# A change to a kernel

A Trainium2 kernel in Tile for eight cores. Each change is traced through the code before it is run; then its result is given, and at the end why.

## The inputs

From the reference program:

~~~python
D_MODEL = 1024
BATCH = 1
SEQ = 1024
DEPTH = 1
PLE_DIM = 256
HG_WIDTH = 512
HG_HEADS = 4
HG_DK = HG_WIDTH // HG_HEADS
HG_CHUNK = 64
AT_WIDTH = D_MODEL - HG_WIDTH
AT_HEAD_DIM = 64
AT_Q_HEADS = AT_WIDTH // AT_HEAD_DIM
AT_KV_HEADS = 2
AT_GROUP = AT_Q_HEADS // AT_KV_HEADS
WINDOW = 128
D_FF = 2816
CONV_W = 3
EPS = 1e-6
MASK_VALUE = -1e30
LB_FLOOR = 1e-30
SPLIT_SIZES = [HG_WIDTH, HG_WIDTH, HG_WIDTH, HG_WIDTH, AT_WIDTH,
               AT_KV_HEADS * AT_HEAD_DIM, AT_KV_HEADS * AT_HEAD_DIM]
IN_WIDTH = sum(SPLIT_SIZES)
kernel_name = "hymba_style_hgrn2_swa_sink_convffn_ple"
_drawn_inputs = setup_float32
def setup_float32(seed: int = 0) -> dict:
    key = jax.random.key(0)
    ks = jax.random.split(key, 20)
    f32 = jnp.float32
    nrm = lambda k, shape, s: jax.random.normal(k, shape, f32) * s
    res_scale = (2.0 * DEPTH) ** -0.5
    return {
        "x": nrm(ks[0], (BATCH, SEQ, D_MODEL), 1.0),
        "p": nrm(ks[1], (DEPTH, BATCH, SEQ, PLE_DIM), 1.0),
        "g_mix": 1.0 + nrm(ks[2], (DEPTH, D_MODEL), 0.02),
        "w_in": nrm(ks[3], (DEPTH, D_MODEL, IN_WIDTH), D_MODEL ** -0.5),
        "lb_logits": nrm(ks[4], (DEPTH, HG_WIDTH), 0.1),
        "hg_norm_g": 1.0 + nrm(ks[5], (DEPTH, HG_WIDTH), 0.02),
        "attn_sinks": nrm(ks[6], (DEPTH, AT_Q_HEADS), 0.5),
        "w_out": nrm(ks[7], (DEPTH, D_MODEL, D_MODEL), D_MODEL ** -0.5 * res_scale),
        "g_ffn": 1.0 + nrm(ks[8], (DEPTH, D_MODEL), 0.02),
        "w_up": nrm(ks[9], (DEPTH, D_MODEL, 2 * D_FF), D_MODEL ** -0.5),
        "conv_w": nrm(ks[10], (DEPTH, CONV_W, D_FF), CONV_W ** -0.5),
        "conv_b": nrm(ks[11], (DEPTH, D_FF), 0.01),
        "w_down": nrm(ks[12], (DEPTH, D_FF, D_MODEL), D_FF ** -0.5 * res_scale),
        "g_ple": 1.0 + nrm(ks[13], (DEPTH, D_MODEL), 0.02),
        "w_ple_gate": nrm(ks[14], (DEPTH, D_MODEL, D_MODEL), D_MODEL ** -0.5),
        "w_ple_up": nrm(ks[15], (DEPTH, PLE_DIM, D_MODEL), PLE_DIM ** -0.5 * res_scale),
        "g_final": 1.0 + nrm(ks[16], (D_MODEL,), 0.02),
    }
def setup_float32(seed=0):
    import zlib
    import numpy as np
    out = dict(_drawn_inputs(seed))
    spreads = {}
    factors = {'g_mix': 8.0,
     'hg_norm_g': 28.605,
     'attn_sinks': 200.0,
     'g_ffn': 5.658,
     'conv_b': 33.57,
     'g_ple': 200.0,
     'g_final': 23.358,
     'w_ple_gate': 9.067}
    for name, (base, spread) in spreads.items():
        noise = np.random.default_rng([zlib.crc32(name.encode()), seed]).standard_normal(out[name].shape)
        drawn = base * np.exp(spread * noise) if base else spread * noise
        out[name] = __import__('jax').numpy.asarray(drawn.astype(out[name].dtype))
    for name, factor in factors.items():
        out[name] = (out[name] * factor).astype(out[name].dtype)
    return out
def setup_inputs():
    return {k: jnp.asarray(v).astype(jnp.bfloat16) for k, v in setup_float32(0).items()}
~~~

## The kernel

This version passes the check below. Parts that the changes do not touch are left out, as marked.

~~~python
from concourse import mybir
import concourse.bass as bass
from concourse.masks import make_identity
BF = mybir.dt.bfloat16
F32 = mybir.dt.float32
I32 = mybir.dt.int32
ALU = mybir.AluOpType
ACTF = mybir.ActivationFunctionType
AX = mybir.AxisListType
EPS = 1e-6
SIZES = (128, 128, 96)
WARM1 = 6
NEG = -1e30
GROUPS = [list(range(8))]
MESH = ("core_a", "core_b", "hbm")
def input_shard_spec():
    return {
        "p": (None, None, MESH, None),
        "w_down": (None, MESH, None),
        "conv_w": (None, None, MESH),
        "conv_b": (None, MESH),
    }
def kernel(tc, ins, outs):
    nc = tc.nc
    with (
        tc.sbuf_pool(name="wp", bufs=1) as wp,
        tc.sbuf_pool(name="cp", bufs=1) as cp,
        tc.sbuf_pool(name="sp", bufs=2) as sp,
        tc.psum_pool(name="ps", bufs=1) as psp,
        tc.manual_schedule(),
    ):
        body(tc, nc, ins, outs, wp, cp, sp, psp)
def body(tc, nc, ins, outs, wp, cp, sp, psp):
    V, A, P, T, SY = nc.vector, nc.scalar, nc.gpsimd, nc.tensor, nc.sync
    def bank(name, shape=(128, 512), dt=F32):
        return psp.tile(list(shape), dt, name=name, tag="b", bufs=5)
    def accbank(name, shape=(128, 512), dt=F32):
        return psp.tile(list(shape), dt, name=name, tag="acc", bufs=2)
    def big(i, name, shape=(128, 8, 512)):
        return cp.tile(list(shape), BF, name=name, tag=f"big{i}")
    def tile(name, shape, dt=F32, **kw):
        return cp.tile(list(shape), dt, name=name, **kw)
    x = ins["x"]
    w_in = ins["w_in"][0].rearrange("(k p) c -> p k c", p=128)
    wf, wq, wi, wg, waq = (big(i, n) for i, n in ((2, "wf"), (3, "wq"), (4, "wi"), (5, "wg"), (1, "waq")))
    wkv = wp.tile([128, 8, 256], BF, name="wkv", tag="w4")
    grow = tile("grow", (24, 128), BF)
    A.dma_start(out=wf[:, 0:4, :], in_=w_in[:, 0:4, 512:1024])
    for i, n in enumerate(("g_mix", "g_ffn", "g_ple")):
        A.dma_start(out=grow[i * 8:(i + 1) * 8, :], in_=ins[n][0].rearrange("(k p) -> k p", p=128))
    spid = SY.partition_id()
    xo = tile("xo", (128, 1024), BF, tag="t2e")
    xp = tile("xp", (128, 1024), BF, tag="t2d")
# ... lines 54 to 62 stand in the diff
    V.memset(wz[:], 0.0)
    dumm = tile("dumm", (128, 1))
# ... lines 65 to 71 stand in the diff
    make_identity(nc, ident[:])
    identf = tile("identf", (128, 128))
    V.tensor_copy(out=identf[:], in_=ident[:])
    si = tile("si", (128, 32), I32)
    ti = tile("ti", (128, 32), I32)
    P.iota(si[:], pattern=[[0, 32]], base=0, channel_multiplier=1)
# ... lines 78 to 83 stand in the diff
    V.tensor_single_scalar(si[:], si[:], 31, op=ALU.bitwise_and)
    V.tensor_tensor(out=xi[:], in0=si[:], in1=ti[:], op=ALU.bitwise_xor)
# ... lines 86 to 96 stand in the diff
            T.matmul(wb[:], lhsT=wz[:, 0:128], rhs=rhs, start=True, stop=True)
    junk = tile("junk", (128, 1024), BF)
    junk2 = tile("junk2", (128, 512), BF)
# ... lines 100 to 109 stand in the diff
    def transposed(src, name):
        tp = bank(name + "_tp", (128, 8, 128), BF)
# ... lines 112 to 122 stand in the diff
    uu = tile("uu", (128, 8, 256), BF, tag="t4c")
    ug = tile("ug", (128, 2, 8, 128), F32, tag="t8a")
# ... lines 125 to 176 stand in the diff
                T.matmul(ps[:, h, :], lhsT=w[:, k, h * 128:(h + 1) * 128], rhs=uu[:, k, 128:256],
                         start=(k == 0), stop=(k == 7))
    def projN(ps, w):
        for k in range(8):
            T.matmul(ps[:], lhsT=uu[:, k, 128:256], rhs=w[:, k, :], start=(k == 0), stop=(k == 7))
    LEV = (1, 2, 4, 8, 16, 32, 64)
    QAall = tile("QAall", (128, 8, 512), BF, tag="t8a")
    KCall = tile("KCall", (128, 8, 512), BF, tag="t8b")
# ... lines 185 to 207 stand in the diff
    q0b = tile("q0b", (128, 512), BF)
    V.tensor_tensor(out=q0b[:], in0=psq2, in1=sq[:], op=ALU.mult)
    V.tensor_tensor(out=QA[0], in0=q0b[:], in1=f[:], op=ALU.mult)
    psl = [bank("pslA", (128, 4, 4, 32)), None]
    def small_level(i, qt, kt):
        pa = psl[i // 4]
        for h in range(4):
            for b in range(4):
# ... lines 216 to 222 stand in the diff
        qo, qn, ko, kn = view(QA[i]), view(QA[i + 1]), view(KC[i]), view(KC[i + 1])
        tv = TT[m][:, 0:2 * nb].rearrange("p (n two) -> p n two", two=2)
        t0 = tv[:, :, 0].unsqueeze(2).to_broadcast([128, nb, m])
        t1 = tv[:, :, 1].unsqueeze(2).to_broadcast([128, nb, m])
        n0 = nb // 4
        V.tensor_tensor(out=qn[:, :, 1, :], in0=qo[:, :, 1, :], in1=t0, op=ALU.mult)
        V.tensor_tensor(out=kn[:, 0:n0, 0, :], in0=ko[:, 0:n0, 0, :], in1=t1[:, 0:n0], op=ALU.mult)
# ... lines 230 to 288 stand in the diff
                  in_=TT[128][:].unsqueeze(2).to_broadcast([128, 4, 2]))
    V.tensor_copy(out=sendb[:, :, 0:64], in_=pst[:].rearrange("p h (two v) -> p (h two) v", two=2))
    rec1 = tile("rec1", (128, 8, 33))
# ... lines 292 to 336 stand in the diff
    es = tile("es", (128, 8))
    rs = tile("rs", (128, 8))
    nsink = tile("nsink", (128, 8))
    V.tensor_scalar(out=nsink[:].rearrange("p (g h i) -> p g h i", g=2, h=2),
                    in0=sinkb[:].rearrange("p (g i h) -> p g h i", g=2, i=2), scalar1=-1.0, scalar2=None, op0=ALU.mult)
# ... lines 342 to 431 stand in the diff
    ua = [uab[:, 0], uab[:, 1], big(1, "ua2")[:]]
    h1Ts = tile("h1Ts", (128, 8, 128))
    h1 = tile("h1", (128, 1024))
    sqb = tile("sqb", (128, 8, 128), BF, tag="t2c")
    rball = tile("rball", (128, 8, 128), F32, tag="t4c")
    wd = [wp.tile([s, 1024], BF, name=f"wd{j}") for j, s in enumerate(SIZES)]
    wpu = wp.tile([128, 2, 1024], BF, name="wpu", tag="w4")
    wpg_v = ins["w_ple_gate"][0].rearrange("(k p) c -> p k c", p=128)
    wpg = [big(4 + o, f"wpg{o}", (128, 4, 1024)) for o in range(2)]
    gfin = tile("gfin", (128, 1024), BF, tag="t2d")
    with tc.collective(replica_groups=GROUPS, shared_outs=[uab[:], ua[2], rball[:]], sems=4) as cc:
        ns = []
        def ag(o, dst, src):
            ns.append(cc.remote_dma_broadcast_einops(dst, src, remote_sem=cc.sems[o], repeat="R p f -> S p R f"))
        d0 = 0
        for o, nk in enumerate(PC):
            for d in range(d0, d0 + nk):
                for k in range(4):
                    T.matmul(hT[d], lhsT=w_out[:, k, d * 128:(d + 1) * 128], rhs=yT[:, k, :],
                             start=False, stop=(k == 3 and d == d0 + nk - 1))
            src = hTb[o][:]
            V.tensor_tensor(out=u2[o][:], in0=src,
                            in1=gT[:, 8 + d0:8 + d0 + nk].unsqueeze(2).to_broadcast([128, nk, 128]), op=ALU.mult)
            A.activation(out=sqb[:, d0:d0 + nk, :], in_=src, func=ACTF.Square, scale=1.0 / 32.0)
            ag(o, ua[o], u2[o][:].rearrange("p k t -> p (k t)"))
# ... lines 457 to 483 stand in the diff
    for j, s in enumerate(SIZES):
        cps = accbank("cps", (128, 4), BF)
        T.transpose(cps[0:s, :], crow[:, j * 128:j * 128 + s], ident[0:4, 0:4])
        V.tensor_copy(out=cT[0:s, j, :], in_=cps[0:s, :])
    pTt = tile("pTt", (128, 2, 128), BF)
    tpp = accbank("tpp", (128, 2, 128), BF)
    for k in range(2):
        T.transpose(tpp[:, k, :], pin[:, k * 128:(k + 1) * 128], ident[:])
# ... lines 492 to 497 stand in the diff
        s = SIZES[j]
        for k in ks:
            o, i = KP[k]
            T.matmul(ps[:], lhsT=w[:, k, j * 128:j * 128 + s],
                     rhs=ua[o].rearrange("p r (i t) -> p r i t", t=128)[:, 4 * rh:4 * rh + 4, i, :],
                     start=(k == 0), stop=(k == 7))
    gls = {}
    gla = tile("gla", (128, 3, 512), F32, tag="t8b")
    def conv_gate(ps, j, rh):
        s, c = SIZES[j], 512 * rh
        V.tensor_tensor(out=apad[j][:, 2 + c:2 + c + 512], in0=ps[:], in1=rbf[0:s, c:c + 512], op=ALU.mult)
        cv = sp.tile([128, 512], F32, name="cv", tag="cc_")
        V.tensor_scalar(out=cv[0:s], in0=apad[j][:, 2 + c:514 + c], scalar1=cT[0:s, j, 2:3],
                        scalar2=cT[0:s, j, 3:4], op0=ALU.mult, op1=ALU.add)
        V.scalar_tensor_tensor(out=cv[0:s], in0=apad[j][:, 1 + c:513 + c], scalar=cT[0:s, j, 1:2],
                               in1=cv[0:s], op0=ALU.mult, op1=ALU.add)
# ... lines 514 to 530 stand in the diff
        ps = bank("psu", (SIZES[j], 512))
        up_mm(ps, wub, j, 0, range(8))
        gated(ps, j, 0)
    for j in range(3):
        ps = bank("psu", (SIZES[j], 512))
        up_mm(ps, wua, j, 1, range(8))
        conv_gate(ps, j, 1)
    for nh in range(2):
        ps = accbank("pspu")
        for k in range(2):
            T.matmul(ps[:], lhsT=pTt[:, k, :], rhs=wpu[:, k, nh * 512:(nh + 1) * 512], start=(k == 0), stop=(k == 1))
        A.copy(out=pu[:, nh * 512:(nh + 1) * 512], in_=ps[:])
    for j in range(3):
        ps = bank("psu", (SIZES[j], 512))
        up_mm(ps, wub, j, 1, range(8))
        gated(ps, j, 1)
    KT = (3, 2, 2, 1)
    K0 = (0, 3, 5, 7)
    hh = tile("hh", (128, 2, 1024), F32, tag="t8a")
    h2, hg3 = hh[:, 0], hh[:, 1]
    ssq = tile("ssq", (128, 4))
    pt_, rt_ = [], []
    for lst, o, nm in ((pt_, 2, "part"), (rt_, 0, "rec")):
        b0, b1 = (big(o + i, f"{nm}{i}", (128, 4096)) for i in range(2))
        for t, lo, nk in ((b0, 0, 3), (b1, 0, 2), (b1, 2048, 2), (b0, 3072, 1)):
            lst.append(t[:, lo:lo + 1024 * nk].rearrange("p (s f) -> p s f", s=8))
    part, rec = pt_, rt_
    u3 = tile("u3", (128, 8, 128), BF, tag="t2a")
# ... lines 559 to 565 stand in the diff
        for r in range(8):
            T.matmul(ps[:], lhsT=ident[:], rhs=rec[q][:, r, :], start=(r == 0), stop=(r == 7))
        V.tensor_tensor(out=h2[:, c], in0=ps[:], in1=h1[:, c], op=ALU.add)
        A.activation(out=junk[:, c], in_=h2[:, c], func=ACTF.Square, scale=1.0 / 32.0, accum_out=ssq[:, q:q + 1])
    def rtrans(q):
        n = KT[q]
        tp = bank("u3t", (128, n, 128))
        for i in range(n):
            k = K0[q] + i
            T.transpose(tp[:, i, :], h2[:, k * 128:(k + 1) * 128], identf[:])
        V.tensor_tensor(out=u3[:, K0[q]:K0[q] + n, :], in0=tp[:],
                        in1=gT[:, 16 + K0[q]:16 + K0[q] + n].unsqueeze(2).to_broadcast([128, n, 128]), op=ALU.mult)
    def rgate(q):
        for k in range(K0[q], K0[q] + KT[q]):
            for nh in range(2):
                T.matmul(gate[nh][:], lhsT=u3[:, k, :], rhs=wpg[k // 4][:, k % 4, nh * 512:(nh + 1) * 512],
                         start=(k == 0), stop=(k == 7))
    with tc.collective(replica_groups=GROUPS, shared_outs=[*rec], sems=4) as cc:
        ns = []
        for q in range(4):
            w = 128 * KT[q]
            per = 512 // w
            for i0 in range(0, 8, per):
                ps = bank("psd", (128, per, w))
                for i in range(per):
                    rb = i0 + i
                    for j in range(3):
                        T.matmul(ps[:, i, :], lhsT=hid[j][rb // 4][:, (rb % 4) * 128:(rb % 4 + 1) * 128],
                                 rhs=wd[j][:, K0[q] * 128:K0[q] * 128 + w], start=(j == 0), stop=(j == 2))
                (A.copy if (i0 // per) % 2 else V.tensor_copy)(out=part[q][:, i0:i0 + per, :], in_=ps[:])
            ns.append(cc.remote_dma_broadcast_einops(rec[q], part[q], remote_sem=cc.sems[q],
                                                     rearrange="R p S f -> S p R f"))
        for q in range(4):
            cc.wait_inc(cc.sems[q], ns[q], acquire=[rec[q]])
# ... lines 600 to 605 left out
        l3 = bank("l3", (128, 128))
        for r in range(8):
            T.matmul(l3[:], lhsT=rec[3][:, r, :], rhs=ident[:], start=(r == 0), stop=(r == 7))
        V.scalar_tensor_tensor(out=u3[:, 7, :], in0=l3[:], scalar=gT[:, 23:24], in1=h1g[:], op0=ALU.mult, op1=ALU.add)
# ... lines 610 to 614 left out
    def rstd_sum(parts, n, name):
        r = tile(name, (128, 1))
        V.tensor_scalar(out=r[:], in0=parts[:, 0:1], scalar1=parts[:, 1:2], scalar2=EPS, op0=ALU.add, op1=ALU.add)
        for i in range(2, n):
            V.tensor_tensor(out=r[:], in0=r[:], in1=parts[:, i:i + 1], op=ALU.add)
        P.tensor_tensor(out=r[:], in0=r[:], in1=mhalf[:, 0:1], op=ALU.pow)
# ... lines 621 to 625 left out
    hv = [slice(nh * 512, (nh + 1) * 512) for nh in range(2)]
    for c, nh in zip(hv, range(2)):
        A.activation(out=gt[:, c], in_=gate[nh][:], func=ACTF.Sigmoid, scale=r2[:, 0:1])
    for c, nh in zip(hv, range(2)):
        V.tensor_tensor(out=gt[:, c], in0=gt[:, c], in1=pu[:, c], op=ALU.mult)
        V.tensor_tensor(out=h3[:, c], in0=h2[:, c], in1=gt[:, c], op=ALU.add)
        A.activation(out=junk[:, c], in_=h3[:, c], func=ACTF.Square, scale=1.0 / 32.0, accum_out=ss3[:, nh:nh + 1])
        if nh == 0:
            P.tensor_tensor(out=hg3[:, c], in0=h3[:, c], in1=gfin[:, c], op=ALU.mult)
# ... lines 635 to 638 left out
    V.tensor_tensor(out=hg3[:, hv[1]], in0=h3[:, hv[1]], in1=gfin[:, hv[1]], op=ALU.mult)
    A.activation(out=fin[0], in_=hg3[:, hv[0]], func=ACTF.Copy, scale=r3[:, 0:1])
    V.tensor_scalar(out=fin[1], in0=hg3[:, hv[1]], scalar1=r3[:, 0:1], scalar2=None, op0=ALU.mult)
    out_v = outs[0][0].rearrange("(r p) d -> p r d", p=128)
    with tc.collective(replica_groups=GROUPS, shared_outs=[fa[0][:], fa[1][:]], sems=2) as cc:
        ns = []
        for o in range(2):
            ns.append(cc.remote_dma_broadcast_einops(fa[o][:], fin[o], remote_sem=cc.sems[o], repeat="R p f -> S p R f"))
        for o in range(2):
            cc.wait_inc(cc.sems[o], ns[o], acquire=[fa[o][:]])
            SY.dma_start(out=out_v[:, :, o * 512:(o + 1) * 512], in_=fa[o][:])
~~~

## The check

Each version is built for the chip and then run in the instruction-level simulator with its race detector on. The run must end, and the outputs must be finite and agree with the reference within bounds. A version can fail by a data race, a semaphore race, a deadlock, NaN or inf, wrong values, a read of memory that it has not written, or a refusal by the build. The simulator fills memory that was never written with NaN and refuses most reads of bytes that still belong to an earlier tile. Tile gives a tile its slot at its first write; tiles of one tag take their slots in the order in which the code first writes them, while other ready work may be reordered; a deadlock over slots is found when the kernel is built.

## Change 1, to the kernel above

~~~diff
--- before.py
+++ after.py
@@ -54,9 +54,6 @@
     SY.dma_start(out=xo[:], in_=x[0, bass.ds(spid * 128, 128), :])
     SY.dma_start(out=wf[:, 4:8, :], in_=w_in[:, 4:8, 512:1024])
     SY.dma_start(out=xp[:], in_=x[0, bass.ds(((spid + 7) % 8) * 128, 128), :])
-    SY.dma_start(out=wq[:], in_=w_in[:, :, 0:512])
-    SY.dma_start(out=wkv[:], in_=w_in[:, :, 2560:2816])
-    SY.dma_start(out=wi[:], in_=w_in[:, :, 1024:1536])
     tab = tile("tab", (128, 8, 8))
     cm = tile("cm", (128, 8))
     wz = tile("wz", (128, 512), BF)
@@ -65,7 +62,7 @@
     V.memset(dumm[:], 0.0)
     ones_f = tile("ones_f", (128, 128))
     V.memset(ones_f[:], 1.0)
-    ones_b = tile("ones_b", (128, 128), BF)
+    ones_b = tile("ones_b", (128, 1), BF)
     V.memset(ones_b[:], 1.0)
     A.activation(out=dumm[:], in_=dumm[:], func=ACTF.Sigmoid)
     ident = tile("ident", (128, 128), BF)
@@ -78,6 +75,28 @@
     P.iota(ti[:], pattern=[[1, 32]], base=0, channel_multiplier=0)
     mhalf = tile("mhalf", (128, 4))
     P.memset(mhalf[:], -0.5)
+    P.memset(tab[:], 1.0)
+    P.affine_select(out=tab[:], in_=tab[:], pattern=[[1, 8], [-1, 8]], compare_op=ALU.is_ge,
+                    fill=0.0, base=-1, channel_multiplier=0)
+    SY.dma_start(out=cm[:], in_=tab[:, bass.ds(spid, 1), :].rearrange("p a b -> p (a b)"))
+    SY.dma_start(out=wq[:], in_=w_in[:, :, 0:512])
+    SY.dma_start(out=wkv[:], in_=w_in[:, :, 2560:2816])
+    SY.dma_start(out=wi[:], in_=w_in[:, :, 1024:1536])
+    sinkb = tile("sinkb", (128, 8), BF)
+    SY.dma_start(out=sinkb[:], in_=ins["attn_sinks"][0:1, :].to_broadcast([128, 8]))
+    SY.dma_start(out=waq[:], in_=w_in[:, :, 2048:2560])
+    SY.dma_start(out=wg[:], in_=w_in[:, :, 1536:2048])
+    hgn = tile("hgn", (128, 512), BF)
+    SY.dma_start(out=hgn[:], in_=ins["hg_norm_g"][0:1, :].to_broadcast([128, 512]))
+    w_out = wp.tile([128, 8, 1024], BF, name="w_out")
+    wov = ins["w_out"][0].rearrange("(k p) c -> p k c", p=128)
+    SY.dma_start(out=w_out[:, 4:6, :], in_=wov[:, 4:6, :])
+    band = tile("band", (128, 256))
+    P.memset(band[:], 0.0)
+    P.affine_select(out=band[:, 0:128], in_=band[:, 0:128], pattern=[[1, 128]], compare_op=ALU.is_ge,
+                    fill=NEG, base=-1, channel_multiplier=-1)
+    P.affine_select(out=band[:, 128:256], in_=band[:, 128:256], pattern=[[-1, 128]], compare_op=ALU.is_ge,
+                    fill=NEG, base=0, channel_multiplier=1)
     xf = tile("xf", (128, 32))
     ge = tile("ge", (128, 32))
     xi = tile("xi", (128, 32), I32)
@@ -86,11 +105,11 @@
     V.tensor_tensor(out=ge[:], in0=ti[:], in1=si[:], op=ALU.is_ge)
     V.tensor_scalar(out=xf[:], in0=xi[:], scalar1=1.0, scalar2=None, op0=ALU.add)
     V.tensor_tensor(out=xf[:], in0=xf[:], in1=ge[:], op=ALU.mult)
-    msk = {}
-    for m in (0, 1, 2, 4, 8, 16):
-        msk[m] = tile(f"msk{m}", (128, 4, 32), I32)
-        V.tensor_scalar(out=msk[m][:], in0=xf[:].unsqueeze(1).to_broadcast([128, 4, 32]), scalar1=float(m + 1),
-                        scalar2=None, op0=ALU.is_ge)
+    geq = tile("geq", (128, 7, 32), BF)
+    for i, m in enumerate((0, 1, 2, 4, 8, 16, 32)):
+        V.tensor_scalar(out=geq[:, i], in0=xf[:], scalar1=float(m + 1), scalar2=None, op0=ALU.is_ge)
+    msk = tile("msk", (128, 6, 32), BF)
+    V.tensor_tensor(out=msk[:], in0=geq[:, 0:6], in1=geq[:, 1:7], op=ALU.subtract)
     def warm(n, rhs):
         wb = psp.tile([128, 512], F32, name="wb", tag="wb", bufs=1)
         for _ in range(n):
@@ -100,10 +119,12 @@
     warm(8, wz[:])
     def sumsq(src, name):
         ss = tile(name + "_ss", (128, 2))
-        r = tile(name + "_r", (128, 1))
         A.activation(out=junk[:, 0:512], in_=src[:, 0:512], func=ACTF.Square, scale=1.0 / 32.0, accum_out=ss[:, 0:1])
         V.scalar_tensor_tensor(out=junk2[:], in0=src[:, 512:1024], scalar=1.0 / 1024.0, in1=src[:, 512:1024],
                                op0=ALU.mult, op1=ALU.mult, accum_out=ss[:, 1:2])
+        return ss
+    def rstd(ss, name):
+        r = tile(name + "_r", (128, 1))
         V.tensor_scalar(out=r[:], in0=ss[:, 0:1], scalar1=ss[:, 1:2], scalar2=EPS, op0=ALU.add, op1=ALU.add)
         P.tensor_tensor(out=r[:], in0=r[:], in1=mhalf[:, 0:1], op=ALU.pow)
         return r
@@ -112,11 +133,13 @@
         for k in range(8):
             T.transpose(tp[:, k, :], src[:, k * 128:(k + 1) * 128], ident[:])
         return tp
-    def row_scale(r, name):
+    def row_scale_pe(r, name):
         dg = sp.tile([128, 128], F32, name=name + "_dg", tag="dg")
         V.tensor_scalar(out=dg[:], in0=identf[:], scalar1=r[:, 0:1], scalar2=None, op0=ALU.mult)
         rb = accbank(name + "_rb", (128, 128))
         T.matmul(rb[:], lhsT=ones_f[:], rhs=dg[:], start=True, stop=True)
+        return rb
+    def row_scale_sb(rb, name):
         rbs = sp.tile([128, 128], F32, name=name + "_rbs", tag="rbs")
         V.tensor_copy(out=rbs[:], in_=rb[:])
         return rbs
@@ -125,52 +148,27 @@
     def gained(tp, s):
         for k in range(8):
             A.activation(out=ug[:, s, k, :], in_=tp[:, k, :], func=ACTF.Copy, scale=gT[:, k:k + 1])
-    def scaled(rbs, s):
-        for o in (0, 4):
-            V.tensor_tensor(out=uu[:, o:o + 4, 128 * s:128 * s + 128], in0=ug[:, s, o:o + 4, :],
-                            in1=rbs[:].unsqueeze(1).to_broadcast([128, 4, 128]), op=ALU.mult)
+    def scaled(rbs, s, o):
+        V.tensor_tensor(out=uu[:, o:o + 4, 128 * s:128 * s + 128], in0=ug[:, s, o:o + 4, :],
+                        in1=rbs[:].unsqueeze(1).to_broadcast([128, 4, 128]), op=ALU.mult)
     gT = tile("gT", (128, 24))
     gps = accbank("gps", (128, 24), BF)
     T.transpose(gps[:], grow[:], ident[0:24, 0:24])
     V.tensor_copy(out=gT[:], in_=gps[:])
-    ro_ = sumsq(xo, "xo")
+    sso_ = sumsq(xo, "xo")
+    ro_ = rstd(sso_, "xo")
     xo_tp = transposed(xo, "xo")
     gained(xo_tp, 1)
     warm(3, wz[:])
-    rbso = row_scale(ro_, "xo")
+    rbo = row_scale_pe(ro_, "xo")
+    ssp_ = sumsq(xp, "xp")
+    rbso = row_scale_sb(rbo, "xo")
     warm(2, wz[:])
-    scaled(rbso, 1)
-    rp_ = sumsq(xp, "xp")
     xp_tp = transposed(xp, "xp")
+    scaled(rbso, 1, 0)
+    scaled(rbso, 1, 4)
+    rp_ = rstd(ssp_, "xp")
     gained(xp_tp, 0)
-    P.memset(tab[:], 1.0)
-    P.affine_select(out=tab[:], in_=tab[:], pattern=[[1, 8], [-1, 8]], compare_op=ALU.is_ge,
-                    fill=0.0, base=-1, channel_multiplier=0)
-    SY.dma_start(out=cm[:], in_=tab[:, bass.ds(spid, 1), :].rearrange("p a b -> p (a b)"))
-    sinkb = tile("sinkb", (128, 8), BF)
-    SY.dma_start(out=sinkb[:], in_=ins["attn_sinks"][0:1, :].to_broadcast([128, 8]))
-    SY.dma_start(out=waq[:], in_=w_in[:, :, 2048:2560])
-    hgn = tile("hgn", (128, 512), BF)
-    SY.dma_start(out=wg[:], in_=w_in[:, :, 1536:2048])
-    SY.dma_start(out=hgn[:], in_=ins["hg_norm_g"][0:1, :].to_broadcast([128, 512]))
-    band = tile("band", (128, 256))
-    P.memset(band[:], 0.0)
-    P.affine_select(out=band[:, 0:128], in_=band[:, 0:128], pattern=[[1, 128]], compare_op=ALU.is_ge,
-                    fill=NEG, base=-1, channel_multiplier=-1)
-    P.affine_select(out=band[:, 128:256], in_=band[:, 128:256], pattern=[[-1, 128]], compare_op=ALU.is_ge,
-                    fill=NEG, base=0, channel_multiplier=1)
-    attT = tile("attT", (128, 4, 128), BF)
-    P.memset(attT[:], 0.0)
-    att32 = tile("att32", (128, 4, 32), BF)
-    P.memset(att32[:], 0.0)
-    apad = [tile(f"apad{j}", (s, 1026), BF) for j, s in enumerate(SIZES)]
-    for j, s in enumerate(SIZES):
-        P.memset(apad[j][:, 0:2], 0.0)
-    sc = tile("sc", (128, 8, 64), F32, tag="t2c")
-    P.memset(sc[:, 0, :], 0.0)
-    wkd = tile("wkd", (128, 8, 2, 128), BF, tag="wkd")
-    for o in (0, 64):
-        P.tensor_copy(out=wkd[:, :, :, o:o + 64], in_=wkv[:, :, 0:128].rearrange("p k (g d) -> p k g d", g=2))
     def projT(ps, w, hs):
         for h in hs:
             for k in range(8):
@@ -185,23 +183,28 @@
     QA = [QAall[:, i] for i in range(8)]
     KC = [KCall[:, i] for i in range(8)]
     psf = bank("psf", (128, 4, 128))
-    projT(psf, wf, range(1))
-    rbsp = row_scale(rp_, "xp")
-    projT(psf, wf, range(1, 4))
-    scaled(rbsp, 0)
+    projT(psf, wf, range(4))
+    rbp = row_scale_pe(rp_, "xp")
+    psq = bank("psq", (128, 4, 128))
+    projT(psq, wq, range(4))
     f = tile("f", (128, 512), F32, tag="t2a")
     psf2 = psf[:].rearrange("p h t -> p (h t)")
     A.activation(out=f[:], in_=psf2, func=ACTF.Sigmoid)
     A.activation(out=KC[0], in_=psf2, func=ACTF.Sigmoid, scale=-1.0)
+    wkd = tile("wkd", (128, 8, 2, 128), BF, tag="wkd")
+    for o in (0, 64):
+        P.tensor_copy(out=wkd[:, :, :, o:o + 64], in_=wkv[:, :, 0:128].rearrange("p k (g d) -> p k g d", g=2))
     V.tensor_scalar(out=f[:], in0=f[:], scalar1=1e-30, scalar2=None, op0=ALU.add)
     TT = {1: f}
-    for m in LEV:
+    def decay(m):
         nb = 512 // (2 * m)
         tv = TT[m][:, 0:2 * nb].rearrange("p (n two) -> p n two", two=2)
         TT[2 * m] = tile(f"TN{m}", (128, nb))
         V.tensor_tensor(out=TT[2 * m][:], in0=tv[:, :, 0], in1=tv[:, :, 1], op=ALU.mult)
-    psq = bank("psq", (128, 4, 128))
-    projT(psq, wq, range(4))
+    rbsp = row_scale_sb(rbp, "xp")
+    for m in (1, 2):
+        decay(m)
+    scaled(rbsp, 0, 0)
     psq2 = psq[:].rearrange("p h t -> p (h t)")
     sq = sp.tile([128, 512], F32, name="sq", tag="sg_")
     A.activation(out=sq[:], in_=psq2, func=ACTF.Sigmoid)
@@ -216,7 +219,7 @@
                 c0 = h * 128 + b * 32
                 T.matmul(pa[32 * b:32 * b + 32, i % 4, h, :], lhsT=kt[:, c0:c0 + 32], rhs=qt[:, c0:c0 + 32],
                          start=True, stop=True, tile_position=(0, 32 * b))
-    def level(i):
+    def level(i, tasks=()):
         m = LEV[i]
         nb = 512 // (2 * m)
         view = lambda t: t.rearrange("p (n two m) -> p n two m", two=2, m=m)
@@ -230,59 +233,61 @@
         P.tensor_tensor(out=kn[:, n0:nb, 0, :], in0=ko[:, n0:nb, 0, :], in1=t1[:, n0:nb], op=ALU.mult)
         A.activation(out=kn[:, :, 1, :], in_=ko[:, :, 1, :], func=ACTF.Copy)
         A.activation(out=qn[:, :, 0, :], in_=qo[:, :, 0, :], func=ACTF.Copy)
+    level(0)
+    decay(4)
+    scaled(rbsp, 0, 4)
     psk = bank("psk", (128, 2, 256))
     for g in range(2):
         for k in range(8):
             T.matmul(psk[:, g, :], lhsT=wkd[:, k, g, :], rhs=uu[:, k, :], start=(k == 0), stop=(k == 7))
-    kT = tile("kT", (128, 2, 256), BF)
-    A.activation(out=kT[:], in_=psk[:], func=ACTF.Copy)
+    level(1)
+    decay(8)
     small_level(0, q0b[:], KC[0])
-    level(0)
     small_level(1, QA[0], KC[0])
-    level(1)
+    level(2)
+    decay(16)
     psv = accbank("psv", (128, 2, 128))
     for s in range(2):
         for k in range(8):
             T.matmul(psv[:, s, :], lhsT=uu[:, k, 128 * s:128 * s + 128], rhs=wkv[:, k, 128:256],
                      start=(k == 0), stop=(k == 7))
     small_level(2, QA[1], KC[1])
-    level(2)
     small_level(3, QA[2], KC[2])
     level(3)
-    psl[1] = bank("pslB", (128, 4, 4, 32))
+    decay(32)
     psi = bank("psi")
     projN(psi, wi)
+    level(4)
+    decay(64)
+    level(5)
+    vN = tile("vN", (128, 512), BF)
+    A.activation(out=vN[:], in_=psi[:], func=ACTF.Copy)
+    level(6)
+    kT = tile("kT", (128, 2, 256), BF)
+    A.activation(out=kT[:], in_=psk[:], func=ACTF.Copy)
+    psl[1] = bank("pslB", (128, 4, 4, 32))
     small_level(4, QA[3], KC[3])
-    level(4)
+    psa = bank("psa", (128, 4, 128))
+    projT(psa, waq, range(4))
     small_level(5, QA[4], KC[4])
-    level(5)
+    tk = bank("tk", (128, 4, 128), BF)
+    for h in range(4):
+        T.transpose(tk[:, h, :], KC[7][:, h * 128:(h + 1) * 128], ident[:])
+    kN = tile("kN", (128, 4, 128), BF)
+    V.tensor_copy(out=kN[:], in_=tk[:])
     pa = psl[1]
     for h in range(4):
         for b in (0, 64):
             c0 = h * 128 + b
             T.matmul(pa[b:b + 32, 2, h, :], lhsT=KC[5][:, c0:c0 + 32], rhs=QA[5][:, c0 + 32:c0 + 64],
                      start=True, stop=True, tile_position=(0, b))
-    level(6)
-    vN = tile("vN", (128, 512), BF)
-    A.activation(out=vN[:], in_=psi[:], func=ACTF.Copy)
-    fb = tile("fb", (128, 1))
-    bandb = tile("bandb", (128, 2, 256), BF)
-    V.tensor_scalar(out=fb[:], in0=cm[:, 0:1], scalar1=-1.0, scalar2=-NEG, op0=ALU.add, op1=ALU.mult)
-    for i in range(2):
-        V.tensor_scalar(out=bandb[:, i, 0:128], in0=band[:, 0:128], scalar1=fb[:, 0:1], scalar2=None, op0=ALU.add)
-        V.tensor_copy(out=bandb[:, i, 128:256], in_=band[:, 128:256])
-    tk = bank("tk", (128, 4, 128), BF)
+    pst = bank("pst", (128, 4, 128))
     for h in range(4):
-        T.transpose(tk[:, h, :], KC[7][:, h * 128:(h + 1) * 128], ident[:])
-    kN = tile("kN", (128, 4, 128), BF)
-    V.tensor_copy(out=kN[:], in_=tk[:])
+        T.matmul(pst[:, h, :], lhsT=kN[:, h, :], rhs=vN[:, h * 128:(h + 1) * 128], start=True, stop=True)
     pa64 = accbank("pa64", (64, 4, 64))
     for h in range(4):
         c0 = h * 128
         T.matmul(pa64[:, h, :], lhsT=KC[6][:, c0:c0 + 64], rhs=QA[6][:, c0 + 64:c0 + 128], start=True, stop=True)
-    pst = bank("pst", (128, 4, 128))
-    for h in range(4):
-        T.matmul(pst[:, h, :], lhsT=kN[:, h, :], rhs=vN[:, h * 128:(h + 1) * 128], start=True, stop=True)
     send = tile("send", (128, 8, 33))
     sendb = send[:].bitcast(BF)
     V.tensor_copy(out=send[:, :, 32].rearrange("p (h two) -> p h two", two=2),
@@ -292,45 +297,19 @@
     rec1b = rec1[:].bitcast(BF)
     send2 = tile("send2", (128, 8, 64), BF)
     rec2 = tile("rec2", (128, 8, 64), BF)
-    w_out = wp.tile([128, 8, 1024], BF, name="w_out")
-    wov = ins["w_out"][0].rearrange("(k p) c -> p k c", p=128)
+    sc = tile("sc", (128, 8, 64), F32, tag="t2c")
+    P.memset(sc[:, 0, :], 0.0)
     crow = tile("crow", (4, 352), BF)
     pin = tile("pin", (128, 256), BF)
     wua = wp.tile([128, 8, 352], BF, name="wua")
     wub = wp.tile([128, 8, 352], BF, name="wub")
     w_up = ins["w_up"][0].rearrange("(k p) c -> p k c", p=128)
-    with tc.collective(replica_groups=GROUPS, shared_outs=[rec1[:], rec2[:]], sems=2) as cc:
-        n = cc.remote_dma_broadcast_einops(rec1[:], send[:], remote_sem=cc.sems[0], rearrange="R p S f -> S p R f")
-        P.memset(w_out[:, 4, 0:2], 0.0)
-        SY.dma_start(out=w_out[:, 4:7, :], in_=wov[:, 4:7, :])
-        psa = bank("psa", (128, 4, 128))
-        projT(psa, waq, range(4))
-        aqT = tile("aqT", (128, 4, 128), BF)
-        A.activation(out=aqT[:], in_=psa[:], func=ACTF.Copy, scale=0.125)
-        for i, m in enumerate((0, 1, 2, 4, 8, 16)):
-            V.copy_predicated(att32[:], msk[m][:], psl[i // 4][:, i % 4])
-        cc.wait_inc(cc.sems[0], n, acquire=[rec1[:]])
-        V.tensor_copy(out=sc[:, 1, :], in_=rec1b[:, 0, 0:64])
-        for j in range(1, 7):
-            V.scalar_tensor_tensor(out=sc[:, j + 1, :], in0=sc[:, j, :], scalar=rec1[:, j, 32:33],
-                                   in1=rec1b[:, j, 0:64], op0=ALU.mult, op1=ALU.add)
-        V.tensor_copy(out=send2[:], in_=sc[:])
-        n = cc.remote_dma_broadcast_einops(rec2[:], send2[:], remote_sem=cc.sems[1], rearrange="R p S f -> S p R f")
-        P.memset(w_out[:, 7, 0:2], 0.0)
-        SY.dma_start(out=w_out[:, 7:8, :], in_=wov[:, 7:8, :])
-        SY.dma_start(out=w_out[:, 0:4, :], in_=wov[:, 0:4, :])
-        SY.dma_start(out=crow[0:3, :], in_=ins["conv_w"][0])
-        SY.dma_start(out=crow[3:4, :], in_=ins["conv_b"][0:1, :])
-        SY.dma_start(out=pin[:], in_=ins["p"][0, 0])
-        SY.dma_start(out=wua[:], in_=w_up[:, :, bass.ds(spid * 352, 352)])
-        for b in (0, 64):
-            V.tensor_copy(out=attT[b:b + 32, :, b + 32:b + 64], in_=pa[b:b + 32, 2])
-        V.tensor_copy(out=attT[0:64, :, 64:128], in_=pa64[:])
-        for b in range(4):
-            V.tensor_copy(out=attT[32 * b:32 * b + 32, :, 32 * b:32 * b + 32], in_=att32[32 * b:32 * b + 32])
-        av = tile("av", (128, 2, 128), BF)
-        V.tensor_copy(out=av[:], in_=psv[:])
-        cc.wait_inc(cc.sems[1], n, acquire=[rec2[:]])
+    fb = tile("fb", (128, 1))
+    bandb = tile("bandb", (128, 2, 256), BF)
+    V.tensor_scalar(out=fb[:], in0=cm[:, 0:1], scalar1=-1.0, scalar2=-NEG, op0=ALU.add, op1=ALU.mult)
+    for i in range(2):
+        V.tensor_scalar(out=bandb[:, i, 0:128], in0=band[:, 0:128], scalar1=fb[:, 0:1], scalar2=None, op0=ALU.add)
+        V.tensor_copy(out=bandb[:, i, 128:256], in_=band[:, 128:256])
     mx = tile("mx", (128, 8))
     nmx = tile("nmx", (128, 8))
     sume = tile("sume", (128, 8))
@@ -342,90 +321,138 @@
     yT = tile("yT", (128, 8, 128), BF)
     pr_sb = tile("pr_sb", (128, 8, 256), BF, tag="t4a")
     pT = tile("pT", (128, 8, 2, 128), BF, tag="t4b")
-    scs = []
-    for g in range(2):
-        for hh in range(2):
-            s_ = bank(f"sc{g}{hh}", (128, 2, 256))
-            T.matmul(s_[:], lhsT=ident[:], rhs=bandb[:], start=True, stop=False)
-            for i in range(2):
-                T.matmul(s_[:, i, :], lhsT=aqT[64 * hh:64 * hh + 64, 2 * g + i, :],
-                         rhs=kT[64 * hh:64 * hh + 64, g, :], start=False, stop=(i == 1))
-            b2 = slice(4 * g + 2 * hh, 4 * g + 2 * hh + 2)
-            V.tensor_reduce(out=mx[:, b2], in_=s_[:], axis=AX.X, op=ALU.max)
-            V.scalar_tensor_tensor(out=nmx[:, b2], in0=mx[:, b2], scalar=-1.0, in1=nsink[:, b2],
-                                   op0=ALU.mult, op1=ALU.min)
-            for i in range(2):
-                h, sl = 4 * g + 2 * i + hh, 4 * g + 2 * hh + i
-                A.activation(out=pr_sb[:, h, :], in_=s_[:, i, :], func=ACTF.Exp,
-                             bias=nmx[:, sl:sl + 1], accum_out=sume[:, sl:sl + 1])
-            scs.append(s_)
+    aqT = tile("aqT", (128, 4, 128), BF)
+    av = tile("av", (128, 2, 128), BF)
+    attT = tile("attT", (128, 4, 128), BF)
+    sA = tile("sA", (128, 6, 4, 32), BF)
+    scs = {}
+    def scores(g, hh):
+        s_ = bank(f"sc{g}{hh}", (128, 2, 256))
+        T.matmul(s_[:], lhsT=ident[:], rhs=bandb[:], start=True, stop=False)
+        for i in range(2):
+            T.matmul(s_[:, i, :], lhsT=aqT[64 * hh:64 * hh + 64, 2 * g + i, :],
+                     rhs=kT[64 * hh:64 * hh + 64, g, :], start=False, stop=(i == 1))
+        scs[g, hh] = s_
+    def softmax(g, hh):
+        b2 = slice(4 * g + 2 * hh, 4 * g + 2 * hh + 2)
+        V.tensor_reduce(out=mx[:, b2], in_=scs[g, hh][:], axis=AX.X, op=ALU.max)
+        V.scalar_tensor_tensor(out=nmx[:, b2], in0=mx[:, b2], scalar=-1.0, in1=nsink[:, b2],
+                               op0=ALU.mult, op1=ALU.min)
+        for i in range(2):
+            h, sl = 4 * g + 2 * i + hh, 4 * g + 2 * hh + i
+            A.activation(out=pr_sb[:, h, :], in_=scs[g, hh][:, i, :], func=ACTF.Exp,
+                         bias=nmx[:, sl:sl + 1], accum_out=sume[:, sl:sl + 1])
+    def normalized(g):
         g4 = slice(4 * g, 4 * g + 4)
         V.tensor_tensor(out=es[:, g4], in0=nmx[:, g4], in1=nsink[:, g4], op=ALU.subtract)
         A.activation(out=es[:, g4], in_=es[:, g4], func=ACTF.Exp)
-    psg = bank("psg")
-    projN(psg, wg)
-    po = accbank("po", (128, 4, 128))
-    for h in range(4):
-        T.matmul(po[:, h, :], lhsT=attT[:, h, :], rhs=vN[:, h * 128:(h + 1) * 128], start=True, stop=False)
-        T.matmul(po[:, h, :], lhsT=QA[7][:, h * 128:(h + 1) * 128], rhs=rec2[:, 2 * h:2 * h + 2, :],
-                 start=False, stop=True)
-    A.activation(out=dumm[:], in_=es[:, 0:1], func=ACTF.Sigmoid)
-    sg = sp.tile([128, 512], F32, name="sg", tag="sg_")
-    A.activation(out=sg[:], in_=psg[:], func=ACTF.Sigmoid)
-    gg = tile("gg", (128, 512), F32, tag="t2b")
-    P.tensor_tensor(out=gg[:], in0=sg[:], in1=hgn[:], op=ALU.mult)
-    pvb = accbank("pvb", (128, 4, 128))
-    for g in range(2):
-        g4 = slice(4 * g, 4 * g + 4)
         V.tensor_tensor(out=sume[:, g4], in0=sume[:, g4], in1=es[:, g4], op=ALU.add)
         V.reciprocal(out=rs[:, g4].rearrange("p (i h) -> p i h", i=2),
                      in_=sume[:, g4].rearrange("p (h i) -> p i h", h=2))
         for h in range(4 * g, 4 * g + 4):
             V.tensor_scalar(out=pr_sb[:, h, :], in0=pr_sb[:, h, :], scalar1=rs[:, h:h + 1], scalar2=None, op0=ALU.mult)
+    def probsT(g):
         tps = bank("tps", (128, 4, 2, 128), BF)
         for hh in range(4):
             for s in range(2):
                 T.transpose(tps[:, hh, s, :], pr_sb[:, g * 4 + hh, s * 128:(s + 1) * 128], ident[:])
         V.tensor_copy(out=pT[:, 4 * g:4 * g + 2], in_=tps[:, 0:2])
         A.copy(out=pT[:, 4 * g + 2:4 * g + 4], in_=tps[:, 2:4])
+    def values(g):
         for hh in range(4):
             h = 4 * g + hh
             o = 64 * (h % 2)
             for s in range(2):
                 T.matmul(pvb[o:o + 64, h // 2, :], lhsT=av[:, s, 64 * g:64 * g + 64], rhs=pT[:, h, s, :],
                          start=(s == 0), stop=(s == 1), tile_position=(0, o))
+    with tc.collective(replica_groups=GROUPS, shared_outs=[rec1[:], rec2[:]], sems=2) as cc:
+        n = cc.remote_dma_broadcast_einops(rec1[:], send[:], remote_sem=cc.sems[0], rearrange="R p S f -> S p R f")
+        P.memset(w_out[:, 6, 0:2], 0.0)
+        SY.dma_start(out=w_out[:, 6:8, :], in_=wov[:, 6:8, :])
+        P.memset(w_out[:, 0, 0:2], 0.0)
+        SY.dma_start(out=w_out[:, 0:2, :], in_=wov[:, 0:2, :])
+        A.activation(out=aqT[:], in_=psa[:], func=ACTF.Copy, scale=0.125)
+        A.copy(out=sA[:, 0:4], in_=psl[0][:])
+        A.copy(out=sA[:, 4:6], in_=psl[1][:, 0:2])
+        V.tensor_copy(out=av[:], in_=psv[:])
+        P.memset(attT[:], 0.0)
+        P.tensor_tensor(out=sA[:], in0=sA[:], in1=msk[:].unsqueeze(2).to_broadcast([128, 6, 4, 32]), op=ALU.mult)
+        P.tensor_tensor(out=sA[:, 0:3], in0=sA[:, 0:3], in1=sA[:, 3:6], op=ALU.add)
+        P.tensor_tensor(out=sA[:, 0], in0=sA[:, 0], in1=sA[:, 1], op=ALU.add)
+        for b in range(4):
+            b32 = slice(32 * b, 32 * b + 32)
+            P.tensor_tensor(out=attT[b32, :, b32], in0=sA[b32, 0], in1=sA[b32, 2], op=ALU.add)
+        for g in range(2):
+            for hh in range(2):
+                scores(g, hh)
+        psg = bank("psg")
+        projN(psg, wg)
+        softmax(0, 0)
+        softmax(0, 1)
+        cc.wait_inc(cc.sems[0], n, acquire=[rec1[:]])
+        V.tensor_copy(out=sc[:, 1, :], in_=rec1b[:, 0, 0:64])
+        for j in range(1, 7):
+            V.scalar_tensor_tensor(out=sc[:, j + 1, :], in0=sc[:, j, :], scalar=rec1[:, j, 32:33],
+                                   in1=rec1b[:, j, 0:64], op0=ALU.mult, op1=ALU.add)
+        V.tensor_copy(out=send2[:], in_=sc[:])
+        n = cc.remote_dma_broadcast_einops(rec2[:], send2[:], remote_sem=cc.sems[1], rearrange="R p S f -> S p R f")
+        P.memset(w_out[:, 2, 0:2], 0.0)
+        SY.dma_start(out=w_out[:, 2:4, :], in_=wov[:, 2:4, :])
+        SY.dma_start(out=crow[0:3, :], in_=ins["conv_w"][0])
+        SY.dma_start(out=crow[3:4, :], in_=ins["conv_b"][0:1, :])
+        SY.dma_start(out=pin[:], in_=ins["p"][0, 0])
+        SY.dma_start(out=wua[:], in_=w_up[:, :, bass.ds(spid * 352, 352)])
+        cc.wait_inc(cc.sems[1], n, acquire=[rec2[:]])
+    th = sp.tile([128, 512], F32, name="th", tag="sg_")
+    softmax(1, 0)
+    A.activation(out=th[:], in_=psg[:], func=ACTF.Tanh, scale=0.5)
+    softmax(1, 1)
+    normalized(0)
+    gg = tile("gg", (128, 512), F32, tag="t2b")
+    V.scalar_tensor_tensor(out=gg[:], in0=th[:], scalar=1.0, in1=hgn[:], op0=ALU.add, op1=ALU.mult)
+    for b in (0, 64):
+        V.tensor_copy(out=attT[b:b + 32, :, b + 32:b + 64], in_=pa[b:b + 32, 2])
+    V.tensor_copy(out=attT[0:64, :, 64:128], in_=pa64[:])
+    po = accbank("po", (128, 4, 128))
+    for h in range(4):
+        T.matmul(po[:, h, :], lhsT=attT[:, h, :], rhs=vN[:, h * 128:(h + 1) * 128], start=True, stop=False)
+        T.matmul(po[:, h, :], lhsT=QA[7][:, h * 128:(h + 1) * 128], rhs=rec2[:, 2 * h:2 * h + 2, :],
+                 start=False, stop=True)
     t1_ = tile("t1_", (128, 512), BF)
     y = tile("y", (128, 512), BF)
     sso = tile("sso", (128, 4))
     ro = tile("ro", (128, 4))
-    for h in (0, 1):
+    for h in range(4):
         A.activation(out=junk[:, 0:128], in_=po[:, h, :], func=ACTF.Square, scale=128 ** -0.5, accum_out=sso[:, h:h + 1])
-    V.tensor_tensor(out=t1_[:], in0=po[:].rearrange("p h v -> p (h v)"), in1=gg[:], op=ALU.mult)
-    for h in (2, 3):
-        A.activation(out=junk[:, 0:128], in_=po[:, h, :], func=ACTF.Square, scale=128 ** -0.5, accum_out=sso[:, h:h + 1])
+    pvb = accbank("pvb", (128, 4, 128))
+    probsT(0)
+    V.scalar_tensor_tensor(out=t1_[:], in0=po[:].rearrange("p h v -> p (h v)"), scalar=0.5, in1=gg[:],
+                           op0=ALU.mult, op1=ALU.mult)
     V.tensor_scalar(out=ro[:], in0=sso[:], scalar1=EPS, scalar2=None, op0=ALU.add)
     P.tensor_tensor(out=ro[:], in0=ro[:], in1=mhalf[:, 0:4], op=ALU.pow)
-    A.copy(out=yT[:, 4:8, :], in_=pvb[:])
+    normalized(1)
+    values(0)
+    probsT(1)
     for h in range(4):
         V.tensor_scalar(out=y[:, h * 128:(h + 1) * 128], in0=t1_[:, h * 128:(h + 1) * 128], scalar1=ro[:, h:h + 1],
                         scalar2=None, op0=ALU.mult)
+    values(1)
     PC = (2, 2, 4)
     hTb = [bank(f"hT{i}", (128, nk, 128)) for i, nk in enumerate(PC)]
+    hT = [b_[:, i, :] for b_, nk in zip(hTb, PC) for i in range(nk)]
     for b_, nk in zip(hTb, PC):
         T.matmul(b_[:], lhsT=wz[:, 0:128], rhs=wz[:, 0:128 * nk], start=True, stop=False)
-    hT = [b_[:, i, :] for b_, nk in zip(hTb, PC) for i in range(nk)]
     for d in range(8):
-        for k in (8, 4, 5, 6, 7):
-            c = slice(d * 128, (d + 1) * 128)
-            if k == 8:
-                T.matmul(hT[d], lhsT=xo[:, c], rhs=ident[:], start=False, stop=False)
-            else:
-                T.matmul(hT[d], lhsT=w_out[:, k, c], rhs=yT[:, k, :], start=False, stop=False)
+        T.matmul(hT[d], lhsT=xo[:, d * 128:(d + 1) * 128], rhs=ident[:], start=False, stop=False)
+    A.copy(out=yT[:, 4:8, :], in_=pvb[:])
     ty = bank("ty", (128, 4, 128), BF)
     for k in range(4):
         T.transpose(ty[:, k, :], y[:, k * 128:(k + 1) * 128], ident[:])
-    V.tensor_copy(out=yT[:, 0:2, :], in_=ty[:, 0:2])
-    A.copy(out=yT[:, 2:4, :], in_=ty[:, 2:4])
+    V.tensor_copy(out=yT[:, 0:4, :], in_=ty[:])
+    for d in range(8):
+        for k in (4, 5, 6, 7):
+            T.matmul(hT[d], lhsT=w_out[:, k, d * 128:(d + 1) * 128], rhs=yT[:, k, :], start=False, stop=False)
+    A.activation(out=dumm[:], in_=dumm[:], func=ACTF.Silu)
     KP = [(0, 0), (0, 1), (1, 0), (1, 1), (2, 0), (2, 1), (2, 2), (2, 3)]
     u2 = [tile(f"u2_{o}", (128, nk, 128), BF) for o, nk in enumerate(PC)]
     uab = big(0, "uab", (128, 2, 8, 256))
@@ -457,27 +484,24 @@
             d0 += nk
         P.memset(wub[:, 0, 0:2], 0.0)
         SY.dma_start(out=wub[:], in_=w_up[:, :, bass.ds(spid * 352 + 2816, 352)])
+        msb = accbank("msb", (128, 1))
+        for k in range(8):
+            T.matmul(msb[:], lhsT=sqb[:, k, :], rhs=ones_b[:], start=(k == 0), stop=(k == 7))
+        r1 = tile("r1", (128, 1))
+        V.tensor_scalar(out=r1[:], in0=msb[:], scalar1=EPS, scalar2=None, op0=ALU.add)
+        P.tensor_tensor(out=r1[:], in0=r1[:], in1=mhalf[:, 0:1], op=ALU.pow)
+        warm(2, wz[:])
+        rb1 = row_scale_sb(row_scale_pe(r1, "r1"), "r1")
+        ag(3, rball[:], rb1[:])
+        P.memset(wd[0][:, 0:2], 0.0)
         for j, s in enumerate(SIZES):
             SY.dma_start(out=wd[j][:], in_=ins["w_down"][0, j * 128:j * 128 + s, :])
         SY.dma_start(out=wpu[:], in_=ins["w_ple_up"][0].rearrange("(k p) c -> p k c", p=128))
         for o in range(2):
             SY.dma_start(out=wpg[o][:], in_=wpg_v[:, 4 * o:4 * o + 4, :])
         SY.dma_start(out=gfin[:], in_=ins["g_final"][:].unsqueeze(0).to_broadcast([128, 1024]))
-        msb = accbank("msb", (128, 1))
-        for k in range(8):
-            T.matmul(msb[:], lhsT=sqb[:, k, :], rhs=ones_b[:, 0:1], start=(k == 0), stop=(k == 7))
-        r1 = tile("r1", (128, 1))
-        V.tensor_scalar(out=r1[:], in0=msb[:], scalar1=EPS, scalar2=None, op0=ALU.add)
-        P.tensor_tensor(out=r1[:], in0=r1[:], in1=mhalf[:, 0:1], op=ALU.pow)
-        rb1 = row_scale(r1, "r1")
-        ag(3, rball[:], rb1[:])
         for i, (lo, nk) in enumerate(((0, 2), (2, 2), (4, 4))):
             A.copy(out=h1Ts[:, lo:lo + nk, :], in_=hTb[i][:])
-        for i in range(2):
-            hN = bank("hN")
-            for d in range(4):
-                T.transpose(hN[:, d * 128:(d + 1) * 128], h1Ts[:, 4 * i + d, :], identf[:])
-            A.copy(out=h1[:, 512 * i:512 * i + 512], in_=hN[:])
         for o, dst in enumerate((*ua, rball[:])):
             cc.wait_inc(cc.sems[o], ns[o], acquire=[dst])
     cT = tile("cT", (128, 3, 4))
@@ -492,6 +516,9 @@
     V.tensor_copy(out=pTt[:], in_=tpp[:])
     warm(WARM1, wz[:])
     pu = tile("pu", (128, 1024), BF, tag="t2b")
+    apad = [tile(f"apad{j}", (s, 1026), BF) for j, s in enumerate(SIZES)]
+    for j, s in enumerate(SIZES):
+        P.memset(apad[j][:, 0:2], 0.0)
     hid = [[tile(f"hid{j}_{rh}", (s, 512), BF) for rh in range(2)] for j, s in enumerate(SIZES)]
     rbf = rball[:].rearrange("p r t -> p (r t)")
     def up_mm(ps, w, j, rh, ks):
@@ -514,17 +541,26 @@
         V.scalar_tensor_tensor(out=cv[0:s], in0=apad[j][:, c:512 + c], scalar=cT[0:s, j, 0:1],
                                in1=cv[0:s], op0=ALU.mult, op1=ALU.add)
         sg_ = sp.tile([128, 512], F32, name="sg_", tag="sg_")
-        A.activation(out=sg_[0:s], in_=cv[0:s], func=ACTF.Sigmoid)
+        A.activation(out=sg_[0:s], in_=cv[0:s], func=ACTF.Silu)
         gl = gla[0:s, j, :]
-        P.tensor_tensor(out=gl, in0=cv[0:s], in1=rbf[0:s, c:c + 512], op=ALU.mult)
-        P.tensor_tensor(out=gl, in0=gl, in1=sg_[0:s], op=ALU.mult)
+        P.tensor_tensor(out=gl, in0=sg_[0:s], in1=rbf[0:s, c:c + 512], op=ALU.mult)
         gls[j] = gl
     def gated(ps, j, rh):
         V.tensor_tensor(out=hid[j][rh][:], in0=gls[j], in1=ps[:], op=ALU.mult)
     pss = [bank("psu", (SIZES[j], 512)) for j in range(3)]
-    for ks in ((0, 1), (2, 3), (4, 5, 6, 7)):
+    for ks in ((0, 1), (2, 3)):
         for j in range(3):
             up_mm(pss[j], wua, j, 0, ks)
+    hN = accbank("hN")
+    for d in range(4):
+        T.transpose(hN[:, d * 128:(d + 1) * 128], h1Ts[:, d, :], identf[:])
+    A.copy(out=h1[:, 0:512], in_=hN[:])
+    for j in range(3):
+        up_mm(pss[j], wua, j, 0, (4, 5, 6, 7))
+    hN = accbank("hN")
+    for d in range(4):
+        T.transpose(hN[:, d * 128:(d + 1) * 128], h1Ts[:, 4 + d, :], identf[:])
+    A.copy(out=h1[:, 512:1024], in_=hN[:])
     for j in range(3):
         conv_gate(pss[j], j, 0)
     for j in range(3):
@@ -559,7 +595,7 @@
     h1g = tile("h1g", (128, 128))
     V.tensor_scalar(out=h1g[:], in0=h1Ts[:, 7, :], scalar1=gT[:, 23:24], scalar2=None, op0=ALU.mult)
     gate = [accbank(f"gate{nh}") for nh in range(2)]
-    psr = {}
+    A.activation(out=dumm[:], in_=dumm[:], func=ACTF.Sigmoid)
     def rsum(q):
         c = slice(K0[q] * 128, (K0[q] + KT[q]) * 128)
         ps = bank("psr", (128, 128 * KT[q]))
~~~

### Trace

1. Hunks in order.
- The wq, wkv and wi loads move down behind the `cm` load; `tab`/`cm`, `sinkb`, `waq`, `wg`, `hgn`, `w_out[:, 4:6]` and `band` all move up.
- `ones_b` shrinks to (128, 1). The masks become `geq` (7 levels) and `msk` (6 levels, bf16).
- `sumsq`/`rstd`, `row_scale_pe`/`row_scale_sb` and `scaled(rbs, s, o)` are split.
- `decay` is interleaved with `level`. `psk`, `psi`, `psa`, `tk`, `pst` and `pa64` change order.
- The first collective now holds the `sA` masking, the scores and `psg`. Softmax becomes helper functions.
- The gate uses Tanh and the conv gate uses Silu. `hN` moves to tag `acc`. `apad` and `psr` are moved or dropped.

2. Masks. `xf = (xor+1)*(t>=s)`, and `geq[i]` tests `xf >= m+1` for m = 0,1,2,4,8,16,32. First trip: `geq[0]-geq[1]` is 1 where xor is 0 and t>=s. Middle: i=3 gives xor in [4,8). Last: i=5 gives xor in [16,32), since `geq[6]` is all zero for xor at most 31. The six masks are disjoint. Their sum selects what the nested `copy_predicated` selected.

3. Could a masked-out `psl` entry be NaN or unwritten? `sA[:, 0:4]` reads all of `psl[0]`; levels 0 to 3 each write four heads and four 32-row strips. `sA[:, 4:6]` reads `psl[1][:, 0:2]`, written by levels 4 and 5. The factors are sigmoid products and decays below about 1 times a finite q, so 0 times the value is 0. The folds are 0:3 + 3:6, then 0+1, then 0+2 into `attT[b32, :, b32]`. All six levels arrive once, and the GpSimd operands are all in SBUF. GpSimd cannot touch PSUM by the Trainium skill's PSUM page, and the PSUM reads here are ScalarE copies.

4. `attT`: the memset and the four diagonal writes are on GpSimd; the off-diagonal `pa` and `pa64` copies are on VectorE after the collective. They are traced accesses to one tile, and all precede the `po` matmuls in the code. The zeros remain elsewhere.

5. `decay` against `level`. `level(i)` reads `TT[LEV[i]]`. `decay(1)` and `decay(2)` make TT2 and TT4 before `level(0)`. `decay(4)` comes before `level(1)`, `decay(8)` before `level(2)`, and `decay(32)` makes TT64 before `level(4)`; `level(6)` needs TT64. `decay(64)` makes TT128, which `send` reads. Every name exists before its read.

6. `uu`. `projT` and `projN` read columns 128:256, filled by `scaled(rbso, 1, 0)` and `scaled(rbso, 1, 4)`. `psk` and `psv` read columns 0:128, filled by `scaled(rbsp, 0, 0)` and `scaled(rbsp, 0, 4)`, both written before `psk`. All bytes are covered.

7. Is tag `t8a` safe? `ug` and `QAall` share `t8a` in `cp`, bufs=1. `V.tensor_tensor(out=QA[0], ...)` is `QAall`'s first write, and it stands before `scaled(rbsp, 0, 4)`, which still reads `ug[:, 0, 4:8]`. So `QA[0]` must wait for a release behind a later instruction of the same engine. With strict VectorE order this is a cycle. By the stated slot rule, only first writes within a tag keep their order, and other ready work may be reordered. `scaled(rbsp, 0, 4)` needs `ug` (from `gained`), `rbsp` (copied from `rbp`) and the already placed `uu`. None depends on `QA[0]` or `level(0)`. It is ready and can pass the blocked write, after which `ug` is released. The cycle exists only if `tc.manual_schedule()` forbids that passing, and the printed lines do not say so. This stays the main risk.

8. Banks of tag `b`, five slots. `xo_tp`, `xp_tp`, `psf`, `psq` come first. `psk` is written next and takes the fifth. `pslA` follows, then `psi`. `kT` frees `psk` and `vN` frees `psi` before `pslB`, `psa`, `tk` and `pst` need them: live at `pst` are `pslA`, `pslB`, `psa`, `tk`, `pst`, which is five.

9. Scores: `sc00` to `sc11` take the slots of `tk`, `pst`, `psa` and `pslA`, freed by `kN`, `send`, `aqT` and the `sA` copy. `pslB` stays live because `pa` is read after the collective. That makes five, and `psg` is the sixth. It waits for `softmax(0, 0)` to release `sc00`. That softmax is on VectorE and ScalarE, needs `sc00` and `nsink`, and nothing ahead of it needs `psg`. TensorE alone waits, so no cycle forms.

10. Tag `acc`, two slots: `psv` is freed by `av`, and `pa64` by its `attT` copy, so `po` and then `pvb` fit. `t1_` and the four Squares free `po`; `yT[:, 4:8]` frees `pvb`. `msb`, `r1_rb`, `cps`, `tpp` and the two `hN` follow in turn, each evacuated, before `pspu` and `gate`.

11. `tps`, `hTb` (three) and `ty`: by then `psg` is freed by `th`, the scores by their Exps and `pslB` by `attT`. `pss` needs three; `ty` and others are free and `h1Ts` copies free `hTb`. No stall survives.

12. Arithmetic. `th = tanh(0.5 x)`, `gg = (th+1)*hgn`, and `t1_ = 0.5*po*gg` equal the sigmoid gate. `Silu(cv)*rbf` equals `cv*sigmoid(cv)*rbf`. The Trainium skill's ScalarE page makes table sets a cost of switching, with loads placed before each activation, so the mixture of Exp, Tanh, Silu and Sigmoid changes time only.

13. Weights. `w_out` slices are 4:6, 6:8, 0:2 and 2:4, all eight. The memsets into `w_out[:, 6]`, `[:, 0]`, `[:, 2]` and `wd[0]` are overwritten by the DMA after them. `apad[j][:, 0:2]` is zeroed before `conv_gate`. `normalized(g)` runs after both softmaxes of g, and its `rs` mapping is unchanged. `msb` uses all of `ones_b`. Whether left-out lines use `psr` or a wider `ones_b` is not visible; the printed `rsum` uses neither.

14. Semaphores: each `sems[o]` still gets one broadcast and one `wait_inc`. `rec1` is acquired before `sc`, and `rec2` before `po`.

15. Weighing. The only real fault candidate is the `t8a` cycle of step 7, a build deadlock if VectorE order were rigid. The stated rule lets the ready `scaled(rbsp, 0, 4)` go first, and that line closes it. The masks, banks, gates and weights all close. The forecast is a pass, with a deadlock as the leading alternative.

Verdict before the run: it passes the check (chance of passing: 62 in 100).

### Result

The version deadlocked.

~~~text
concourse.bass_interp.DeadlockException: Deadlock detected!
Tile QAall_268 (needed by I-358, InstTensorTensor from kernel.py::213) is waiting for a slot of tag 't8a' of pool 'cp' (bufs=1); all of that tag's slots are held by ug_202.
If the tiles on a line above must be live at the same time, raise bufs= for their tag or give some of them another tag.
Core 0, ins I-360, InstTensorTensor from kernel.py::231 deadlocked waiting for instruction I-358, InstTensorTensor from kernel.py::213 to complete in instruction I-360
Core 0, ins I-361, InstTensorTensor from kernel.py::232 deadlocked waiting for instruction I-360, InstTensorTensor from kernel.py::231 to start in instruction I-361
Core 0, ins I-364, InstActivation from kernel.py::235 deadlocked waiting for instruction I-358, InstTensorTensor from kernel.py::213 to complete in instruction I-364
Core 0, ins I-366, InstTensorTensor from kernel.py::203 deadlocked waiting for instruction I-361, InstTensorTensor from kernel.py::232 to start in instruction I-366
Core 0, ins I-367, InstTensorTensor from kernel.py::152 deadlocked waiting for instruction I-366, InstTensorTensor from kernel.py::203 to start in instruction I-367
Core 0, ins I-373, InstMatmult from kernel.py::242 deadlocked waiting for instruction I-367, InstTensorTensor from kernel.py::152 to complete in instruction I-373
Core 0, ins I-374, InstMatmult from kernel.py::242 deadlocked waiting for instruction I-367, InstTensorTensor from kernel.py::152 to complete in instruction I-374
Core 0, ins I-374, InstMatmult from kernel.py::242 deadlocked waiting for instruction I-373, InstMatmult from kernel.py::242 to start in instruction I-374
Core 0, ins I-375, InstMatmult from kernel.py::242 deadlocked waiting for ins
~~~

## Trying a fix

Step 7 found the cycle. I-358, `QAall`'s first write at line 213, waits for `ug_202`; its last reader I-367, `scaled(rbsp, 0, 4)` at line 152, queues behind it through I-360, I-361 and I-366. The repair must put that reader before `QA[0]`.

~~~diff
--- before.py
+++ after.py
@@ -206,4 +206,5 @@
         decay(m)
     scaled(rbsp, 0, 0)
+    scaled(rbsp, 0, 4)
     psq2 = psq[:].rearrange("p h t -> p (h t)")
     sq = sp.tile([128, 512], F32, name="sq", tag="sg_")
@@ -236,5 +237,4 @@
     level(0)
     decay(4)
-    scaled(rbsp, 0, 4)
     psk = bank("psk", (128, 2, 256))
     for g in range(2):
~~~

Both halves of `ug[:, 0]` are read before `QA[0]` is written, so `t8a` is released by earlier VectorE work. `scaled(rbsp, 0, 4)` needs only `rbsp` and `ug`, so its new place waits on nothing later. No tile or byte is added. Recounting tags `b` and `acc` in engine order finds a slot for each tile. The remaining risk is a fault in the rest of the large change that the build stop hid. Chance of passing: 82 in 100.

The patched version passed the check.

The run confirms that reading `ug[:, 0, 4:8]` before the first write of `QAall` removes the deadlock, and the check found no second fault; the patched version was not run on a chip. The patch cures the fault. It gives up one interleaving: `level(0)` and `decay(4)` no longer stand before `scaled(rbsp, 0, 4)`. Just before the write to `QA[0]`, after the `q0b` multiply, is another place for the call. Moving the reader was not the only repair, as "must" above says: the message also offers a larger `bufs=`, which would take more SBUF, or another tag.

## Why change 1 failed

A one-slot tag passes to its next tile only when every use of the old tile is done, and under the kept engine order that last use must not stand behind the new tile's first write. The message's "to start" links between instructions that share no data show that VectorE kept the written order. Before the change, `scaled(rbsp, 0)` stood whole ahead of the write to `QA[0]`.

On a chip. The build stops while the instructions are being ordered, so no program exists and nothing reaches a chip.

The trace in hindsight. Step 7 found the exact pair and then closed it wrongly: "It is ready and can pass the blocked write, after which `ug` is released." It took the permission that other ready work may be reordered as applying to one engine's stream here, and left `tc.manual_schedule()` as no more than a risk because the printed lines do not define it. The body is opened under `tc.manual_schedule()`, and the change hand-interleaves `decay`, `level` and `scaled`, which is reason to take VectorE's order as written.

Step 15 repeated the error by letting the reordering rule outweigh it. Step 6 checked that `uu` is fully covered but not that its last writer can run. Step 8 counts `tk` among the tiles live at `pst`, but the `pst` matmuls read `kN`, so the copy that is `tk`'s last use is done by then; this slip has no part in the deadlock. Step 5's orders of names hold. The patched version passed with the later order of the banks unchanged, so no further deadlock lay behind this one.

To carry over. When a change under `tc.manual_schedule()` moves the last read of a tile past the first write of another tile with the same one-slot tag, take the written order of each engine as fixed. If both accesses sit on one engine, with the read later, count it as a deadlock. If they sit on different engines, it is still a deadlock when the read waits, through data or through the order of an engine, for an instruction that waits for that first write.
